# A change to a kernel

A Trainium2 kernel in Tile. Each change is traced through the code before it is run; then its result is given, and at the end why.

## The inputs

From the reference program:

~~~python
D_MODEL = 2048
BATCH = 1
SEQ = 256
DEPTH = 1
NORM_EPS = 1e-5
DILATED_CONFIGS = ((128, 1), (512, 4), (2048, 16))
N_ATTN_GROUPS = 3
ATTN_HEADS_PER_GROUP = 8
ATTN_HEAD_DIM = 128
ATTN_WIDTH = N_ATTN_GROUPS * ATTN_HEADS_PER_GROUP * ATTN_HEAD_DIM
ATTN_OUT_WIDTH = ATTN_HEADS_PER_GROUP * ATTN_HEAD_DIM
ATTN_BLOCK = 128
ROPE_DIMS = ATTN_HEAD_DIM // 4
ROPE_THETA = 500000.0
SSD_INNER = 2 * D_MODEL
SSD_HEAD_DIM = 64
SSD_HEADS = SSD_INNER // SSD_HEAD_DIM
SSD_GROUPS = 8
SSD_HEADS_PER_GROUP = SSD_HEADS // SSD_GROUPS
SSD_STATE = 128
SSD_CONV = 4
SSD_CHUNK = 128
SSD_CONV_CH = SSD_INNER + 2 * SSD_GROUPS * SSD_STATE
N_BRANCHES = 2
SPLIT_SIZES = (ATTN_WIDTH, ATTN_WIDTH, ATTN_WIDTH, ATTN_OUT_WIDTH, SSD_INNER, SSD_CONV_CH, SSD_HEADS, N_BRANCHES * D_MODEL)
D_IN_PROJ = sum(SPLIT_SIZES)
kernel_name = "hybrid_dilated_attn_ssd_gated_block"
_drawn_inputs = setup_inputs
def setup_inputs(seed: int = 0) -> dict:
    key = jax.random.key(seed)
    ks = jax.random.split(key, 16)
    f32 = jnp.float32
    x = jax.random.normal(ks[0], (BATCH, SEQ, D_MODEL), f32)
    positions = (jnp.arange(SEQ, dtype=jnp.int32)[None, :]
                 + jax.random.randint(ks[1], (BATCH, 1), 0, 4096, dtype=jnp.int32))
    norm_w = 1.0 + 0.02 * jax.random.normal(ks[2], (DEPTH, D_MODEL), f32)
    w_in = jax.random.normal(ks[3], (DEPTH, D_MODEL, D_IN_PROJ), f32) * D_MODEL ** -0.5
    conv_w = jax.random.normal(ks[4], (DEPTH, SSD_CONV, SSD_CONV_CH), f32) * SSD_CONV ** -0.5
    conv_b = 0.02 * jax.random.normal(ks[5], (DEPTH, SSD_CONV_CH), f32)
    dt0 = jnp.exp(jax.random.uniform(ks[6], (DEPTH, SSD_HEADS), f32, math.log(1e-3), math.log(1e-1)))
    dt_bias = dt0 + jnp.log(-jnp.expm1(-dt0))
    a_log = jnp.log(jax.random.uniform(ks[7], (DEPTH, SSD_HEADS), f32, 1.0, 16.0))
    d_skip = 1.0 + 0.02 * jax.random.normal(ks[8], (DEPTH, SSD_HEADS), f32)
    ssd_norm_w = 1.0 + 0.02 * jax.random.normal(ks[9], (DEPTH, SSD_INNER), f32)
    w_attn_br = jax.random.normal(ks[10], (DEPTH, ATTN_OUT_WIDTH, D_MODEL), f32) * ATTN_OUT_WIDTH ** -0.5
    w_ssd_br = jax.random.normal(ks[11], (DEPTH, SSD_INNER, D_MODEL), f32) * SSD_INNER ** -0.5
    gate_b = 0.02 * jax.random.normal(ks[12], (DEPTH, N_BRANCHES, D_MODEL), f32)
    w_out = jax.random.normal(ks[13], (DEPTH, D_MODEL, D_MODEL), f32) * D_MODEL ** -0.5
    final_norm_w = 1.0 + 0.02 * jax.random.normal(ks[14], (D_MODEL,), f32)
    return {"x": x, "positions": positions, "norm_w": norm_w, "w_in": w_in, "conv_w": conv_w,
            "conv_b": conv_b, "dt_bias": dt_bias, "a_log": a_log, "d_skip": d_skip,
            "ssd_norm_w": ssd_norm_w, "w_attn_br": w_attn_br, "w_ssd_br": w_ssd_br,
            "gate_b": gate_b, "w_out": w_out, "final_norm_w": final_norm_w}
def setup_inputs(seed=0):
    import zlib
    import numpy as np
    out = dict(_drawn_inputs(seed))
    spreads = {}
    factors = {'norm_w': 3.643,
     'conv_b': 15.256,
     'd_skip': 64.0,
     'ssd_norm_w': 28.891,
     'gate_b': 8.0,
     'final_norm_w': 7.75}
    for name, (base, spread) in spreads.items():
        noise = np.random.default_rng([zlib.crc32(name.encode()), seed]).standard_normal(out[name].shape)
        drawn = base * np.exp(spread * noise) if base else spread * noise
        out[name] = jnp.asarray(drawn.astype(out[name].dtype))
    for name, factor in factors.items():
        out[name] = (out[name] * factor).astype(out[name].dtype)
    return out
~~~

## The kernel

This version passes the check below.

~~~python
import math
from contextlib import ExitStack
import numpy as np
import concourse.bacc as bacc
import concourse.bass as bass
import concourse.tile as tile
from concourse import mybir
from concourse.bass_utils import run_bass_kernel_spmd
from concourse.masks import make_identity
from concourse._compat import with_exitstack
F32 = mybir.dt.float32
FR = mybir.dt.float32r
BF = mybir.dt.bfloat16
I32 = mybir.dt.int32
AF = mybir.ActivationFunctionType
OP = mybir.AluOpType
PSUM = bass.MemoryType.PSUM
P = 128
S = 256
DM = 2048
KT = DM // P
HEADS = 8
NG = 3
HD = 128
GROUPS = 8
GH = 8
SSD_HEADS = GROUPS * GH
ROT = 32
CONV = 4
EPS = 1e-5
SCALE = HD ** -0.5
NEG = -1e30
C1 = 6.28125
C2 = 1.93500518798828125e-3
C3 = 3.0133989639580249786376953125e-07
C4 = 2.0 * math.pi - C1 - C2 - C3
ROUND = 12582912.0
PI_LOW = 3.1415925
HALF = 2048.0
WARM = 14
@with_exitstack
def block_kernel(ctx: ExitStack, tc: tile.TileContext, a: dict, out: bass.AP):
    nc = tc.nc
    act, dve, pe, sp, pool = nc.scalar, nc.vector, nc.tensor, nc.sync, nc.gpsimd
    consts = ctx.enter_context(tc.tile_pool(name="consts", bufs=1))
    big = ctx.enter_context(tc.tile_pool(name="big", bufs=1))
    wts = ctx.enter_context(tc.tile_pool(name="wts", bufs=2))
    work = ctx.enter_context(tc.tile_pool(name="work", bufs=1))
    psum = ctx.enter_context(tc.tile_pool(name="psum", bufs=1, space=PSUM))
    cs_dram = nc.dram_tensor("cs_rows", (SSD_HEADS, S), F32, kind="Internal").ap()
    def ps(name, cols, bufs):
        return psum.tile([P, cols], F32, name=name, bufs=bufs)
    def ps_main():
        return ps("mm", 512, 4)
    def ps_tp():
        return ps("tp", 512, 2)
    def ps_o():
        return ps("po", 512, 1)
    def ps_sc():
        return ps("sc", 512, 1)
    def w_tile(name, cols, bufs):
        return work.tile([P, cols], F32, name=name, bufs=bufs)
    def g1():
        return w_tile("g1", 256, 5)
    def s1():
        return w_tile("s1", 256, 3)
    def small(name, eng=pool):
        t = consts.tile(list(a[name].shape), F32, name=name + "_sb")
        eng.dma_start(t, a[name])
        return t
    def every_row(dst, name, eng=pool):
        src = a[name]
        eng.dma_start(dst, bass.AP(tensor=src.tensor, offset=src.offset, ap=[[0, dst.shape[0]], [1, src.shape[1]]]))
    pending = []
    def step(n=2):
        for _ in range(n):
            if pending:
                try:
                    next(pending[0])
                except StopIteration:
                    pending.pop(0)
    def flush():
        while pending:
            step()
    def weights(src):
        cols = src.free_size()
        with tc.high_priority(offset=100000):
            raw = wts.tile([P, 1024], F32, name="raw", bufs=4)
            hi = wts.tile([P, 1024], FR, name="hi", bufs=4)
            lo = wts.tile([P, 1024], FR, name="lo", bufs=4)
            sp.dma_start(raw[:, :cols], src)
            act.copy(hi[:, :cols], raw[:, :cols])
            dve.tensor_sub(lo[:, :cols], raw[:, :cols], hi[:, :cols].bitcast(F32))
        return hi, lo
    def project(src, rhs, n=KT):
        step()
        pt = ps_main()
        for k in range(n):
            if k % 8 == 0:
                hi, lo = weights(src[:, k:k + 8].rearrange("p k c -> p (k c)"))
            w = slice(k % 8 * P, (k % 8 + 1) * P)
            pe.matmul(pt, hi[:, w], rhs[:, k].rearrange("p a t -> p (a t)"), start=k == 0, stop=False)
            pe.matmul(pt[:, :S], lo[:, w], rhs[:, k, 0], start=False, stop=k == n - 1)
        return pt
    def evac(dst, pt, scale=1.0, bias=None):
        tmp = g1()
        if bias is not None:
            act.activation(tmp, pt[:, S:], AF.Identity, bias=bias)
            dve.tensor_add(dst, pt[:, :S], tmp)
        elif scale != 1.0:
            act.mul(tmp, pt[:, S:], scale)
            dve.scalar_tensor_tensor(dst, pt[:, :S], scale, tmp, op0=OP.mult, op1=OP.add)
        else:
            act.copy(tmp, pt[:, S:])
            dve.tensor_add(dst, pt[:, :S], tmp)
    def silu_half(dst, half):
        th = g1()
        act.activation(th, half, AF.Tanh)
        dve.scalar_tensor_tensor(dst, th, 1.0, half, op0=OP.add, op1=OP.mult)
    def split(dst, src):
        act.copy(dst[:, 0], src)
        dve.tensor_sub(dst[:, 1], src, dst[:, 0].bitcast(F32))
    with tc.high_priority(offset=100000):
        nw = small("norm_w", sp)
    ones = consts.tile([P, P], F32, name="ones")
    dve.memset(ones, 1.0)
    ident = consts.tile([P, P], F32, name="ident")
    make_identity(nc, ident)
    warm = ps_main()
    for _ in range(WARM):
        pe.matmul(warm[:, :P], ones, ones, start=True, stop=True)
    xs = big.tile([P, KT, 2, S], FR, name="xs")
    xw = big.tile([P, KT, S], F32, name="xw", tag="ysum")
    xsq = big.tile([P, KT, S], F32, name="xsq", tag="oT")
    xu = big.tile([P, KT, 2, S], FR, name="xu", tag="ym")
    def load_x(i):
        k = slice(2 * i, 2 * i + 2)
        with tc.high_priority(offset=100000):
            sp.dma_start(xw[:, k], a["xT"][:, k])
        act.activation(xsq[:, k], xw[:, k], AF.Square)
        if i:
            pool.tensor_add(xsq[:, 0:2], xsq[:, 0:2], xsq[:, k])
        with tc.high_priority(offset=100000):
            for kk in range(2 * i, 2 * i + 2):
                dve.tensor_scalar(xw[:, kk], xw[:, kk], nw[:, kk:kk + 1], None, op0=OP.mult)
            act.copy(xu[:, k, 0], xw[:, k])
            dve.tensor_sub(xu[:, k, 1], xw[:, k], xu[:, k, 0].bitcast(F32))
    def rsqrt_mean(dst, total, n, tmp, tmp2):
        dve.tensor_scalar(tmp, total, 1.0 / n, EPS, op0=OP.mult, op1=OP.add)
        act.activation(tmp2, tmp, AF.Sqrt)
        dve.reciprocal(dst, tmp2)
        dve.tensor_mul(tmp2, dst, dst)
        dve.tensor_mul(tmp2, tmp2, tmp)
        dve.tensor_scalar(tmp2, tmp2, -0.5, 1.5, op0=OP.mult, op1=OP.add)
        dve.tensor_mul(dst, dst, tmp2)
    H = SSD_HEADS
    NV = NG * HD
    def apart(v):
        return v.rearrange("p (a h) -> p h a", h=2)
    def value_product(src, rhs, n, before=None):
        pv = [ps_main(), ps_main()]
        for kc in range(8):
            if before is not None:
                before(kc)
            hi, lo = weights(src[kc])
            for k in range(2):
                kk = kc * 2 + k
                w = slice(k * n, (k + 1) * n)
                x_hi, x_lo = apart(rhs[:, kk, 0]), apart(rhs[:, kk, 1])
                for t in range(2):
                    pe.matmul(pv[t][:, :n], x_hi[:, t], hi[:, w], start=kk == 0, stop=False)
                    pe.matmul(pv[t][:, :n], x_hi[:, t], lo[:, w], start=False, stop=False)
                    pe.matmul(pv[t][:, :n], x_lo[:, t], hi[:, w], start=False, stop=kk == KT - 1)
        return pv
    def values(pv, scale=1.0):
        v = w_tile("v", 2 * NV, 1).rearrange("p (t c) -> p t c", t=2)
        for t in range(2):
            act.mul(v[:, t], pv[t][:, :NV], scale if isinstance(scale, float) else scale[t])
        return v
    tok = consts.tile([P, 5, H], F32, name="tok")
    dt_b = consts.tile([P, H], F32, name="dt_b")
    every_row(dt_b, "dt_bias")
    a_neg = small("a_log")
    pv0 = value_product(a["w_v0"], xu, NV + H, before=load_x)
    pool.tensor_add(xsq[:, 0], xsq[:, 0], xsq[:, 1])
    tot = ps_o()
    for t in range(2):
        pe.matmul(tot[:, t:t + 1], apart(xsq[:, 0])[:, t], ones[:, :1], start=True, stop=True)
    rcol = work.tile([P, 6], F32, name="rcol")
    rsqrt_mean(rcol[:, 0:2], tot[:, 0:2], DM, rcol[:, 2:4], rcol[:, 4:6])
    rstd_ps = ps_tp()
    for t in range(2):
        pe.matmul(rstd_ps[:, t * P:(t + 1) * P], rcol[:, t:t + 1].to_broadcast([P, P]), ident, start=True, stop=True)
    rstd = w_tile("prev", 512, 1)[:, :S]
    act.copy(apart(rstd), rstd_ps[:, :S].rearrange("p (h a) -> p h a", h=2))
    def normalize():
        for i in range(4):
            k = slice(4 * i, 4 * i + 4)
            dve.tensor_mul(xw[:, k], xw[:, k], rstd[:, None, :].to_broadcast([P, 4, S]))
            act.copy(xs[:, k, 0], xw[:, k])
            dve.tensor_sub(xs[:, k, 1], xw[:, k], xs[:, k, 0].bitcast(F32))
            yield
    v0 = values(pv0, [rcol[:, 0:1], rcol[:, 1:2]])
    xv = w_tile("cb", S + P, 1)[:, :2 * H]
    for t in range(2):
        dve.scalar_tensor_tensor(xv[:, t * H:(t + 1) * H], pv0[t][:, NV:NV + H], rcol[:, t:t + 1], dt_b,
                                 op0=OP.mult, op1=OP.add)
    oT = big.tile([P, HEADS, 2, S], FR, name="oT", tag="oT")
    def step_sizes():
        scratch = w_tile("eight", GH * S, 1)
        e, r, s2, pol = (scratch[:, i * P:(i + 1) * P] for i in range(4))
        dve.scalar_tensor_tensor(e, xv, -1.0, xv, op0=OP.mult, op1=OP.max)
        act.activation(e, e, AF.Exp, scale=-1.0)
        dve.tensor_scalar(r, e, 2.0, None, op0=OP.add)
        dve.reciprocal(r, r)
        dve.tensor_mul(r, r, e)
        dve.tensor_mul(s2, r, r)
        dve.tensor_scalar(pol, s2, 2.0 / 15.0, None, op0=OP.mult)
        yield
        for n in (13, 11, 9, 7, 5, 3):
            dve.scalar_tensor_tensor(pol, pol, 2.0 / n, s2, op0=OP.add, op1=OP.mult)
        dve.scalar_tensor_tensor(pol, pol, 2.0, r, op0=OP.add, op1=OP.mult)
        dve.scalar_tensor_tensor(e, xv, 0.0, pol, op0=OP.max, op1=OP.add)
        act.activation(a_neg, a_neg, AF.Exp)
        dve.tensor_scalar(a_neg, a_neg, -1.0, None, op0=OP.mult)
        yield
        dp = ps_tp()
        for t in range(2):
            pe.transpose(dp[:H, t * P:(t + 1) * P], e[:, t * H:(t + 1) * H], ident)
        dt, cs, da, ex = (scratch[:H, 768 + i * S:768 + (i + 1) * S] for i in range(4))
        act.copy(apart(dt), dp[:H, :S].rearrange("p (h a) -> p h a", h=2))
        yield
        dve.tensor_scalar(da, dt, a_neg, None, op0=OP.mult)
        for c in range(2):
            ch = slice(c * P, (c + 1) * P)
            dve.tensor_tensor_scan(cs[:, ch], ones[:H], da[:, ch], 0.0, op0=OP.mult, op1=OP.add)
        pool.dma_start(cs_dram, cs)
        dve.tensor_scalar(ex[:, :P], cs[:, :P], -1.0, cs[:, P - 1:P], op0=OP.mult, op1=OP.add)
        yield
        t = ps_tp()
        for i, src in enumerate((dt[:, :P], dt[:, P:], cs[:, :P], cs[:, P:], ex[:, :P])):
            pe.transpose(t[:, i * H:(i + 1) * H], src, ident[:H, :H])
        act.copy(tok, t[:, :5 * H].rearrange("p (i h) -> p i h", h=H))
        yield
    def room(name):
        return consts.tile(list(a[name].shape), F32, name=name + "_sb")
    freq, sign, tri, conv_w, conv_b, d_col, ssd_nw, gate_b = late = [
        room(n) for n in ("inv_freq", "sign", "tri", "conv_w", "conv_b", "d_col", "ssd_norm_w", "gate_b")]
    mask = consts.tile([P, 2 * 512], BF, name="mask")
    def after_start(t):
        pool.tensor_copy(t, rcol[:, 0:1])
    def constants():
        mask_f = w_tile("cme", GH * P, 1)
        for t in (conv_w[:, 0, 0:1], conv_b[:, 0:1], mask_f[:, 0:1]):
            after_start(t)
        for t, n in zip(late, ("inv_freq", "sign", "tri", "conv_w", "conv_b", "d_col", "ssd_norm_w", "gate_b")):
            pool.dma_start(t, a[n])
        pool.dma_start(mask_f, a["mask"])
        yield
        act.mul(conv_w, conv_w, 0.5)
        act.mul(conv_b, conv_b, 0.5)
        act.copy(mask, mask_f)
        yield
    cosb = consts.tile([ROT, S], F32, name="cosb")
    sinb = consts.tile([ROT, S], F32, name="sinb")
    def angles():
        pi = work.tile([ROT, S], I32, name="pos_i", tag="za")
        every_row(pi, "pos")
        ang, n, nh = (s1()[:ROT] for _ in range(3))
        dve.tensor_copy(ang, pi)
        dve.tensor_scalar(ang, ang, freq, None, op0=OP.mult)
        dve.tensor_scalar(n, ang, 1.0 / (2.0 * math.pi), ROUND, op0=OP.mult, op1=OP.add)
        dve.tensor_scalar(n, n, ROUND, None, op0=OP.subtract)
        dve.tensor_scalar(nh, n, 1.0 / HALF, ROUND, op0=OP.mult, op1=OP.add)
        dve.tensor_scalar(nh, nh, ROUND, HALF, op0=OP.subtract, op1=OP.mult)
        dve.tensor_sub(n, n, nh)
        yield
        for c in (C1, C2, C3, C4):
            dve.scalar_tensor_tensor(ang, nh, -c, ang, op0=OP.mult, op1=OP.add)
            dve.scalar_tensor_tensor(ang, n, -c, ang, op0=OP.mult, op1=OP.add)
        dve.tensor_scalar(ang, ang, PI_LOW, -PI_LOW, op0=OP.min, op1=OP.max)
        act.activation(sinb, ang, AF.Sin)
        act.activation(cosb, ang, AF.Sin, scale=0.5)
        dve.tensor_scalar(sinb, sinb, sign, None, op0=OP.mult)
        dve.tensor_mul(cosb, cosb, cosb)
        dve.tensor_scalar(cosb, cosb, -2.0, 1.0, op0=OP.mult, op1=OP.add)
        yield
    sq_sum = consts.tile([P, S], F32, name="sq_sum")
    def ssd_stream(g):
        xbc = w_tile("six", 6 * S, 2).rearrange("p (i t) -> p i t", t=S)
        for i in range(6):
            ct = g * 4 + i if i < 4 else 32 + (i - 4) * GROUPS + g
            pt = project(a["w_xbc"][ct], xs)
            xc = work.tile([P, S + CONV - 1], F32, name="xc", bufs=2)
            dve.memset(xc[:, :CONV - 1], 0.0)
            evac(xc[:, CONV - 1:], pt)
            acc = g1()
            act.activation(acc, xc[:, CONV - 1:], AF.Identity, bias=conv_b[:, ct:ct + 1],
                           scale=conv_w[:, ct, CONV - 1:CONV])
            for j in range(CONV - 1):
                dve.scalar_tensor_tensor(acc, xc[:, j:j + S], conv_w[:, ct, j:j + 1], acc,
                                         op0=OP.mult, op1=OP.add)
            silu_half(xbc[:, i], acc)
        flush()
        zs = w_tile("four", 4 * S, 1).rearrange("p (i t) -> p i t", t=S)
        for i in range(4):
            pt = project(a["w_z"][8 + g * 4 + i], xs)
            zh = g1()
            evac(zh, pt, scale=0.5)
            silu_half(zs[:, i], zh)
        return xbc, zs
    def ssd_side(g, xbc, zs):
        hs = slice(g * GH, (g + 1) * GH)
        b, c = xbc[:, 4], xbc[:, 5]
        csb = w_tile("eight", GH * S, 1).rearrange("p (j t) -> p j t", t=S)
        pool.dma_start(csb, bass.AP(tensor=cs_dram.tensor, offset=cs_dram.offset + g * GH * S,
                                    ap=[[0, P], [S, GH], [1, S]]))
        cb_ps = ps_o()
        pe.matmul(cb_ps[:, :S], b[:, :P], c, start=True, stop=True)
        pe.matmul(cb_ps[:, S:S + P], b[:, P:], c[:, P:], start=True, stop=True)
        cb = w_tile("cb", S + P, 1)
        dve.tensor_mul(cb[:, :P], cb_ps[:, :P], tri)
        dve.tensor_mul(cb[:, S:], cb_ps[:, S:S + P], tri)
        act.copy(cb[:, P:S], cb_ps[:, P:S])
        yield
        xdt = w_tile("xdt", 2 * 512, 1).rearrange("p (c f) -> p c f", c=2)
        heads = lambda v: v.rearrange("p (j e) -> p j e", e=64)
        for ch in range(2):
            t = ps_tp()
            for i in range(4):
                pe.transpose(t[:, i * P:(i + 1) * P], xbc[:, i, ch * P:(ch + 1) * P], ident)
            dve.tensor_mul(heads(xdt[:, ch]), heads(t), tok[:, ch, hs, None].to_broadcast([P, GH, 64]))
            yield
        m1 = w_tile("cme", GH * P, 1).rearrange("p (j l) -> p j l", l=P)
        for dst, src, col, lo in ((m1, csb[:, :, P:], 3, S), (csb[:, :, :P], csb[:, :, :P], 2, 0),
                                  (csb[:, :, P:], csb[:, :, P:], 4, P)):
            for j in range(GH):
                bias = tok[:, col, g * GH + j:g * GH + j + 1]
                if col == 4:
                    act.activation(dst[:, j], src[:, j], AF.Exp, bias=bias)
                else:
                    act.activation(dst[:, j], src[:, j], AF.Relu, bias=bias, scale=-1.0)
            if col != 4:
                act.activation(dst, dst, AF.Exp, scale=-1.0)
            dve.tensor_mul(dst, dst, cb[:, None, lo:lo + P].to_broadcast([P, GH, P]))
            yield
        for i in range(4):
            y = ps_o() if i % 2 else ps_sc()
            for h in range(2):
                j = 2 * i + h
                e = slice(j * 64, (j + 1) * 64)
                rows = slice(h * 64, (h + 1) * 64)
                pe.matmul(y[rows, :S], xdt[:, 0, e], csb[:, j], start=True, stop=False)
                pe.matmul(y[rows, P:S], xdt[:, 1, e], m1[:, j], start=False, stop=True)
            ct = g * 4 + i
            yz = s1()
            dve.scalar_tensor_tensor(yz, xbc[:, i], d_col[:, ct:ct + 1], y[:, :S], op0=OP.mult, op1=OP.add)
            dve.tensor_mul(yz, yz, zs[:, i])
            if ct == 0:
                act.activation(sq_sum, yz, AF.Square)
            else:
                q = s1()
                act.activation(q, yz, AF.Square)
                dve.tensor_add(sq_sum, sq_sum, q)
            dst = ym[:, ct % KT]
            act.mul(dst[:, 0], yz, ssd_nw[:, ct:ct + 1])
            dve.scalar_tensor_tensor(dst[:, 1], yz, ssd_nw[:, ct:ct + 1], dst[:, 0].bitcast(F32),
                                     op0=OP.mult, op1=OP.subtract)
            yield
    swap = [(i + ROT // 2) % ROT for i in range(ROT)]
    def head_stream(h):
        src = xs if h else xu
        qk = w_tile("six", 6 * S, 2).rearrange("p (i t) -> p i t", t=S)
        for g in range(NG):
            for i, base in ((g, 0), (NG + g, NG * HEADS)):
                pt = project(a["w_qk"][base + g * HEADS + h], src)
                dst = qk[:, i].rearrange("p (h a) -> p h a", h=2)
                tmp = g1()
                act.copy(tmp, pt[:, S:])
                if h:
                    dve.tensor_add(dst, apart(pt[:, :S]), apart(tmp))
                else:
                    dve.tensor_add(tmp, pt[:, :S], tmp)
                    dve.tensor_mul(dst, apart(tmp), apart(rstd))
        flush()
        zh = g1()
        evac(zh, project(a["w_z"][h], src), scale=0.5)
        if h == 0:
            dve.tensor_mul(zh, zh, rstd)
        za = w_tile("za", S, 1)
        silu_half(za, zh)
        v = v0 if h == 0 else values(value_product(a["w_v"][h - 1], xs, NV))
        return qk, za, v
    def head_side(h, qk, za, v):
        both = w_tile("eight", GH * S, 1)
        sw = both[:ROT, :6 * S].rearrange("p (i t) -> p i t", t=S)
        rot = qk[:ROT]
        dve.stream_shuffle(sw, rot, swap)
        dve.tensor_mul(sw, sw, sinb[:, None, :].to_broadcast([ROT, 6, S]))
        dve.tensor_mul(rot, rot, cosb[:, None, :].to_broadcast([ROT, 6, S]))
        dve.tensor_add(rot, rot, sw)
        yield
        probs = w_tile("cme", 2 * 512, 1)
        pT = w_tile("xdt", 2 * 512, 1)
        o = ps_o()
        for t in range(2):
            tk = slice(t * P, (t + 1) * P)
            sc = ps_sc()
            pe.matmul(sc[:, :S], qk[:, 0, tk], qk[:, NG], start=True, stop=True)
            for g in (1, 2):
                pe.matmul(sc[:, (g + 1) * P:(g + 2) * P], qk[:, g, tk], qk[:, NG + g, tk], start=True, stop=True)
            p = probs[:, t * 512:(t + 1) * 512]
            st = work.tile([P, 4], F32, name="st", bufs=2)
            dve.tensor_tensor_reduce(p, sc, mask[:, t * 512:(t + 1) * 512], -SCALE, 3e38, op0=OP.add, op1=OP.min,
                                     accum_out=st[:, 0:1])
            act.activation(p, p, AF.Exp, bias=st[:, 0:1], scale=-1.0, accum_out=st[:, 1:2])
            dve.reciprocal(st[:, 2:3], st[:, 1:2])
            dve.tensor_scalar(p, p, st[:, 2:3], None, op0=OP.mult)
            yield
            tp = ps_tp()
            for i in range(4):
                pe.transpose(tp[:, i * P:(i + 1) * P], p[:, i * P:(i + 1) * P], ident)
            pt = pT[:, t * 512:(t + 1) * 512]
            act.copy(pt, tp)
            yield
        for t in range(2):
            for i, (kt, g) in enumerate(((0, 0), (1, 0), (t, 1), (t, 2))):
                pe.matmul(o[:, t * P:(t + 1) * P], v[:, kt, g * HD:(g + 1) * HD],
                          pT[:, t * 512 + i * P:t * 512 + (i + 1) * P], start=i == 0, stop=i == 3)
        oz = s1()
        dve.tensor_mul(apart(oz), o[:, :S].rearrange("p (h a) -> p h a", h=2), apart(za))
        split(oT[:, h], oz)
        yield
    def ssd_project(half):
        for m in range(KT):
            pt = project(a["w_ssd"][half, m], ym)
            tmp = g1()
            act.copy(tmp, pt[:, S:])
            if half:
                dve.tensor_add(ysum[:, m], ysum[:, m], tmp)
                dve.tensor_add(ysum[:, m], ysum[:, m], pt[:, :S])
            else:
                dve.tensor_add(ysum[:, m], pt[:, :S], tmp)
    def run_ssd(g):
        pending.append(ssd_side(g, *ssd_stream(g)))
    def run_head(h):
        pending.append(head_side(h, *head_stream(h)))
    pending += [normalize(), constants(), step_sizes(), angles()]
    run_head(0)
    ysum = big.tile([P, KT, S], F32, name="ysum", tag="ysum")
    ym = big.tile([P, KT, 2, S], FR, name="ym", tag="ym")
    for g in range(4):
        run_ssd(g)
    for h in range(1, 4):
        run_head(h)
    ssd_project(0)
    flush()
    for g in range(4, 8):
        run_ssd(g)
    for h in range(4, 8):
        run_head(h)
    flush()
    rs = consts.tile([P, S], F32, name="rs")
    tot2 = ps_o()
    pe.matmul(tot2[:, :S], ones, sq_sum, start=True, stop=True)
    rsqrt_mean(rs, tot2[:, :S], 2 * DM, g1(), g1())
    ssd_project(1)
    for m in range(KT):
        th = []
        for br in range(2):
            i = br * KT + m
            lg = g1()
            evac(lg, project(a["w_gate"][i], xs), bias=gate_b[:, i:i + 1])
            act.activation(lg, lg, AF.Tanh, scale=0.5)
            th.append(lg)
        ya = g1()
        evac(ya, project(a["w_attn"][m], oT, HEADS))
        dve.scalar_tensor_tensor(ya, th[0], 1.0, ya, op0=OP.add, op1=OP.mult)
        ys = ysum[:, m]
        dve.tensor_mul(ys, ys, rs)
        dve.scalar_tensor_tensor(ys, th[1], 1.0, ys, op0=OP.add, op1=OP.mult)
        dve.tensor_add(ya, ya, ys)
        act.mul(ym[:, m, 0], ya, 0.5)
        dve.scalar_tensor_tensor(ym[:, m, 1], ya, 0.5, ym[:, m, 0].bitcast(F32), op0=OP.mult, op1=OP.subtract)
    fw = w_tile("eight", DM, 1)
    every_row(fw, "final_norm_w")
    hres = big.tile([P, 2, DM], F32, name="hres", tag="ysum")
    ss = consts.tile([P, 2, 10], F32, name="ss")
    NB = 5
    edges = [0, 512, 1024, 1536, 1792, 2048]
    def out_block(nb, t, pt, xres):
        cols = slice(edges[nb], edges[nb + 1])
        n = cols.stop - cols.start
        dve.tensor_add(hres[:, t, cols], pt[:, :n], xres[:, t, :n])
        sqt = w_tile("prev", 512, 1)
        act.activation(sqt[:, :n], hres[:, t, cols], AF.Square, accum_out=ss[:, t, nb:nb + 1])
        dve.tensor_mul(hres[:, t, cols], hres[:, t, cols], fw[:, cols])
    def out_norm(t):
        rsqrt_mean(ss[:, t, 6:7], ss[:, t, 5:6], DM, ss[:, t, 7:8], ss[:, t, 8:9])
        for i in range(4):
            cols = slice(i * 512, (i + 1) * 512)
            if i % 2:
                act.mul(hres[:, t, cols], hres[:, t, cols], ss[:, t, 6:7])
            else:
                dve.tensor_scalar(hres[:, t, cols], hres[:, t, cols], ss[:, t, 6:7], None, op0=OP.mult)
            sp.dma_start(out[t * P:(t + 1) * P, cols], hres[:, t, cols])
    def residual(nb):
        n = edges[nb + 1] - edges[nb]
        xres = w_tile("cme", 4 * S, 1).rearrange("p (t c) -> p t c", t=2)
        pool.dma_start(xres[:, :, :n], a["x"].rearrange("(t p) d -> p t d", p=P)[:, :, edges[nb]:edges[nb + 1]])
        return xres
    for nb in range(NB - 1):
        n = edges[nb + 1] - edges[nb]
        xres = residual(nb)
        po = [ps_main(), ps_main()]
        per = 1024 // n
        for kk in range(KT):
            if kk % per == 0:
                hi, lo = weights(a[f"w_out{nb}"][kk // per])
            w = slice(kk % per * n, (kk % per + 1) * n)
            for t in range(2):
                tk = slice(t * P, (t + 1) * P)
                pe.matmul(po[t][:, :n], ym[:, kk, 0, tk], hi[:, w], start=kk == 0, stop=False)
                pe.matmul(po[t][:, :n], ym[:, kk, 0, tk], lo[:, w], start=False, stop=False)
                pe.matmul(po[t][:, :n], ym[:, kk, 1, tk], hi[:, w], start=False, stop=kk == KT - 1)
        for t in range(2):
            out_block(nb, t, po[t], xres)
    nb = NB - 1
    n = edges[nb + 1] - edges[nb]
    xres = residual(nb)
    wl = big.tile([P, 2, KT, n], FR, name="wl", tag="xs")
    for i in range(4):
        raw = wts.tile([P, 1024], F32, name="raw", bufs=4)
        sp.dma_start(raw, a[f"w_out{nb}"][i])
        k = slice(4 * i, 4 * i + 4)
        r3 = raw.rearrange("p (k c) -> p k c", k=4)
        act.copy(wl[:, 0, k], r3)
        dve.tensor_sub(wl[:, 1, k], r3, wl[:, 0, k].bitcast(F32))
    for t in range(2):
        tk = slice(t * P, (t + 1) * P)
        pt = ps_main()
        for kk in range(KT):
            pe.matmul(pt[:, :n], ym[:, kk, 0, tk], wl[:, 0, kk], start=kk == 0, stop=False)
            pe.matmul(pt[:, :n], ym[:, kk, 0, tk], wl[:, 1, kk], start=False, stop=False)
            pe.matmul(pt[:, :n], ym[:, kk, 1, tk], wl[:, 0, kk], start=False, stop=kk == KT - 1)
        out_block(nb, t, pt, xres)
        dve.tensor_reduce(ss[:, t, 5:6], ss[:, t, :NB], axis=mybir.AxisListType.X, op=OP.add)
        out_norm(t)
def layouts(x, positions, norm_w, w_in, conv_w, conv_b, dt_bias, a_log, d_skip, ssd_norm_w,
            w_attn_br, w_ssd_br, gate_b, w_out, final_norm_w):
    c = np.ascontiguousarray
    x, w = np.asarray(x)[0], np.asarray(w_in)[0]
    def blocks(cols):
        return c(cols.reshape(KT, P, -1, P).transpose(2, 1, 0, 3))
    sizes = (3072, 3072, 3072, 1024, 4096, 6144, SSD_HEADS, 2 * DM)
    q0, k0, v0, za0, zs0, xbc0, dt0, g0 = np.cumsum((0,) + sizes[:-1]).tolist()
    wv = w[:, v0:za0].reshape(8, 2, P, NG, HEADS, HD).transpose(4, 0, 2, 1, 3, 5).reshape(HEADS, 8, P, 2, NG * HD)
    wdt = w[:, dt0:g0].reshape(8, 2, P, SSD_HEADS).transpose(0, 2, 1, 3)
    def per_channel(v):
        return c(np.asarray(v).reshape(-1, P).T)
    key = np.arange(P)
    order = np.arange(S).reshape(-1, 2).T.reshape(-1)
    def mask(half):
        t = order[half * P:(half + 1) * P]
        d = t[:, None] - order[None, :]
        e = t[:, None] - t[None, :]
        rows = [np.where((d >= 0) & (d <= 128), 0.0, NEG)]
        rows += [np.where((e >= 0) & (e % dil == 0), 0.0, NEG) for dil in (4, 16)]
        return np.concatenate(rows, 1).astype(np.float32)
    half = ROT // 2
    freq = (500000.0 ** (-np.arange(half) / half)).astype(np.float32)
    wo = np.asarray(w_out)[0]
    edges = [0, 512, 1024, 1536, 1792, 2048]
    blocks_out = {}
    for i in range(5):
        n = edges[i + 1] - edges[i]
        blocks_out[f"w_out{i}"] = c(wo[:, edges[i]:edges[i + 1]].reshape(-1, 1024 // n, P, n).transpose(0, 2, 1, 3)
                                    .reshape(-1, P, 1024))
    return {
        **blocks_out,
        "xT": c(x.T.reshape(KT, P, S).transpose(1, 0, 2)),
        "x": c(x),
        "pos": c(np.asarray(positions).reshape(1, S)[:, order]),
        "norm_w": per_channel(np.asarray(norm_w)[0]),
        "w_qk": blocks(w[:, q0:v0]),
        "w_v0": c(np.concatenate([wv[0], wdt], -1).reshape(8, P, -1)),
        "w_v": c(wv[1:].reshape(HEADS - 1, 8, P, -1)),
        "w_z": blocks(w[:, za0:xbc0]),
        "w_xbc": blocks(w[:, xbc0:dt0]),
        "w_gate": blocks(w[:, g0:]),
        "conv_w": c(np.asarray(conv_w)[0].reshape(CONV, -1, P).transpose(2, 1, 0)),
        "conv_b": per_channel(np.asarray(conv_b)[0]),
        "dt_bias": np.asarray(dt_bias).reshape(1, -1),
        "a_log": np.asarray(a_log).reshape(-1, 1),
        "d_col": per_channel(np.repeat(np.asarray(d_skip)[0], 64)),
        "ssd_norm_w": per_channel(np.asarray(ssd_norm_w)[0]),
        "w_attn": c(np.asarray(w_attn_br)[0].reshape(HEADS, P, KT, P).transpose(2, 1, 0, 3)),
        "w_ssd": c(np.asarray(w_ssd_br)[0].reshape(2, KT, P, KT, P).transpose(0, 3, 2, 1, 4)),
        "gate_b": per_channel(np.asarray(gate_b)[0]),
        "final_norm_w": np.asarray(final_norm_w).reshape(1, DM),
        "tri": (key[None, :] >= key[:, None]).astype(np.float32),
        "mask": np.concatenate([mask(0), mask(1)], 1),
        "inv_freq": np.concatenate([freq, freq])[:, None].astype(np.float32),
        "sign": np.repeat(np.array([-1.0, 1.0], np.float32), half)[:, None],
    }
def build(arrays):
    nc = bacc.Bacc("TRN2", target_bir_lowering=False, num_devices=1)
    a = {n: nc.dram_tensor(n, v.shape, mybir.dt.from_np(v.dtype), kind="ExternalInput").ap()
         for n, v in arrays.items()}
    out = nc.dram_tensor("out", (S, DM), F32, kind="ExternalOutput").ap()
    with tile.TileContext(nc) as tc:
        block_kernel(tc, a, out)
    return nc
def kernel(**inputs):
    arrays = layouts(**inputs)
    nc = build(arrays)
    r = run_bass_kernel_spmd(nc, [arrays], core_ids=[0])
    return np.asarray(r.results[0]["out"]).reshape(1, S, DM)
~~~

## The check

Each version is built for the chip and then run in the instruction-level simulator with its race detector on. The run must end, and the outputs must be finite and agree with the reference within bounds. A version can fail by a data race, a semaphore race, a deadlock, NaN or inf, wrong values, a read of memory that it has not written, or a refusal by the build. The simulator fills memory that was never written with NaN and refuses most reads of bytes that still belong to an earlier tile. Tile gives a tile its slot at its first write; tiles of one tag take their slots in the order in which the code first writes them, while other ready work may be reordered; a deadlock over slots is found when the kernel is built.

## Change 1, to the kernel above

~~~diff
--- before.py
+++ after.py
@@ -188,12 +188,15 @@
         pe.matmul(tot[:, t:t + 1], apart(xsq[:, 0])[:, t], ones[:, :1], start=True, stop=True)
     rcol = work.tile([P, 6], F32, name="rcol")
     rsqrt_mean(rcol[:, 0:2], tot[:, 0:2], DM, rcol[:, 2:4], rcol[:, 4:6])
-    rstd_ps = ps_tp()
-    for t in range(2):
-        pe.matmul(rstd_ps[:, t * P:(t + 1) * P], rcol[:, t:t + 1].to_broadcast([P, P]), ident, start=True, stop=True)
     rstd = w_tile("prev", 512, 1)[:, :S]
-    act.copy(apart(rstd), rstd_ps[:, :S].rearrange("p (h a) -> p h a", h=2))
+    def rstd_rows():
+        t = ps_tp()
+        for i in range(2):
+            pe.matmul(t[:, i * P:(i + 1) * P], rcol[:, i:i + 1].to_broadcast([P, P]), ident, start=True, stop=True)
+        act.copy(apart(rstd), t[:, :S].rearrange("p (h a) -> p h a", h=2))
     def normalize():
+        yield
+        yield
         for i in range(4):
             k = slice(4 * i, 4 * i + 4)
             dve.tensor_mul(xw[:, k], xw[:, k], rstd[:, None, :].to_broadcast([P, 4, S]))
@@ -224,6 +227,7 @@
         act.activation(a_neg, a_neg, AF.Exp)
         dve.tensor_scalar(a_neg, a_neg, -1.0, None, op0=OP.mult)
         yield
+        yield
         dp = ps_tp()
         for t in range(2):
             pe.transpose(dp[:H, t * P:(t + 1) * P], e[:, t * H:(t + 1) * H], ident)
@@ -236,6 +240,8 @@
             dve.tensor_tensor_scan(cs[:, ch], ones[:H], da[:, ch], 0.0, op0=OP.mult, op1=OP.add)
         pool.dma_start(cs_dram, cs)
         dve.tensor_scalar(ex[:, :P], cs[:, :P], -1.0, cs[:, P - 1:P], op0=OP.mult, op1=OP.add)
+        yield
+        yield
         yield
         t = ps_tp()
         for i, src in enumerate((dt[:, :P], dt[:, P:], cs[:, :P], cs[:, P:], ex[:, :P])):
@@ -301,7 +307,8 @@
                 dve.scalar_tensor_tensor(acc, xc[:, j:j + S], conv_w[:, ct, j:j + 1], acc,
                                          op0=OP.mult, op1=OP.add)
             silu_half(xbc[:, i], acc)
-        flush()
+        if g:
+            flush()
         zs = w_tile("four", 4 * S, 1).rearrange("p (i t) -> p i t", t=S)
         for i in range(4):
             pt = project(a["w_z"][8 + g * 4 + i], xs)
@@ -374,6 +381,8 @@
         for g in range(NG):
             for i, base in ((g, 0), (NG + g, NG * HEADS)):
                 pt = project(a["w_qk"][base + g * HEADS + h], src)
+                if h == 0 and i == 0:
+                    rstd_rows()
                 dst = qk[:, i].rearrange("p (h a) -> p h a", h=2)
                 tmp = g1()
                 act.copy(tmp, pt[:, S:])
@@ -399,7 +408,8 @@
         dve.tensor_mul(sw, sw, sinb[:, None, :].to_broadcast([ROT, 6, S]))
         dve.tensor_mul(rot, rot, cosb[:, None, :].to_broadcast([ROT, 6, S]))
         dve.tensor_add(rot, rot, sw)
-        yield
+        for _ in range(4):
+            yield
         probs = w_tile("cme", 2 * 512, 1)
         pT = w_tile("xdt", 2 * 512, 1)
         o = ps_o()
@@ -417,12 +427,16 @@
             dve.reciprocal(st[:, 2:3], st[:, 1:2])
             dve.tensor_scalar(p, p, st[:, 2:3], None, op0=OP.mult)
             yield
+            yield
+        for t in range(2):
+            p = probs[:, t * 512:(t + 1) * 512]
             tp = ps_tp()
             for i in range(4):
                 pe.transpose(tp[:, i * P:(i + 1) * P], p[:, i * P:(i + 1) * P], ident)
             pt = pT[:, t * 512:(t + 1) * 512]
             act.copy(pt, tp)
             yield
+        yield
         for t in range(2):
             for i, (kt, g) in enumerate(((0, 0), (1, 0), (t, 1), (t, 2))):
                 pe.matmul(o[:, t * P:(t + 1) * P], v[:, kt, g * HD:(g + 1) * HD],
@@ -445,8 +459,9 @@
         pending.append(ssd_side(g, *ssd_stream(g)))
     def run_head(h):
         pending.append(head_side(h, *head_stream(h)))
-    pending += [normalize(), constants(), step_sizes(), angles()]
+    pending += [normalize(), angles(), constants()]
     run_head(0)
+    pending.append(step_sizes())
     ysum = big.tile([P, KT, S], F32, name="ysum", tag="ysum")
     ym = big.tile([P, KT, 2, S], FR, name="ym", tag="ym")
     for g in range(4):
~~~

### Trace

1. The diff, in order.
 - `rstd_ps` goes away. `rstd_rows()` now takes a `tp` PSUM tile, runs two matmuls from `rcol` and copies into `rstd` (tag `prev`).
 - `normalize` gains two leading `yield`s.
 - `step_sizes` gains one `yield` before the `dp` transposes and two before the `tok` transposes (tags `eight`, `tp`, `cb`; `tok`, `cs_dram`).
 - `ssd_stream` flushes only `if g` (tags `six`, `four`).
 - `head_stream` calls `rstd_rows()` once, when `h == 0 and i == 0`.
 - `head_side` yields four times after the rotation and twice per score trip. The transposes move to a second loop over `probs` (`cme`, `xdt`, `tp`), with one more `yield` after it.
 - `pending` becomes `[normalize(), angles(), constants()]`, and `step_sizes()` is appended after `run_head(0)`.

2. Is `rstd` written before `normalize` reads it? Each `project` begins with `step()`, which is two `next` calls on `pending[0]`. In `head_stream(0)` the first project makes calls 1 and 2, which hit the two new `yield`s. `rstd_rows()` is then issued. Project 2 makes calls 3 and 4, the i=0 and i=1 trips, and these read `rstd` after its write. The `dve.tensor_mul(dst, apart(tmp), apart(rstd))` for i=0 also follows the call. `i` is 0 only for g=0, since the other values are NG+g, so there is one call. This place closes.

3. Operands of `rstd_rows`: the matmuls use SBUF operands and a PSUM output, as the removed lines did. Each is a start-and-stop group on its own 128 columns of one bank. The second start clears bits over the bank but not data, per the Trainium skill on PSUM, and nothing accumulates afterwards. `act.copy` then reads PSUM. Legal.

4. The reordered `pending` list, counted call by call. Calls 3 to 6 are the four trips of `normalize`. Project 4 begins with call 7, which ends `normalize` and pops it, and call 8, which starts `angles`. Project 5 makes call 9 (second part of `angles`) and call 10 (its end). Project 6 makes call 11 (first part of `constants`) and call 12 (second part). The flush then ends `constants`.

5. What does `angles` read that `constants` writes? Call 8 runs `dve.tensor_scalar(ang, ang, freq, None, op0=OP.mult)`. Call 9 runs `dve.tensor_scalar(sinb, sinb, sign, None, op0=OP.mult)`. Both names come from `freq, sign, tri, ... = late = [room(n) for n in (...)]`, and `room` only returns `consts.tile(...)`; it issues no DMA. The one loop that fills them is in `constants`: `pool.dma_start(t, a[n])` over `late`, in call 11.

6. Could another line write `freq` earlier? `small` is used for `norm_w` and `a_log` only. `after_start` touches `conv_w`, `conv_b` and `mask_f` only. `every_row` serves `dt_bias`, `pos` and `final_norm_w`. No write of `freq` precedes call 8, and none of `sign` precedes call 9.

7. Could the scheduler move the DMA ahead of the read? Dependencies follow the traced order: the read at call 8 comes first and the DMA at call 11 is a later write of the same bytes, so it is ordered behind the read. In the before version the list was `[normalize(), constants(), step_sizes(), angles()]`, where the loads came first. After the change, `freq` is read with no writer before it, on every schedule. If that read were let through, the NaN fill would enter `ang`; the min/max clamp and the Sin follow it, and `sinb` and `cosb` would be built from wrong angles.

8. Slot view of the same fault: a tile takes its slot at its first write, and the first write of `freq` comes after its first read. The read therefore refers to a tile that holds no slot yet. Whether this is refused as an unwritten read or appears as a wait on a slot is builder behaviour not shown; the root is a read of unwritten memory.

9. Does the late `step_sizes` deliver `tok` and `cs_dram` in time? After `run_head(0)`, `pending` is `[head_side(0), step_sizes]`. `ssd_stream(0)` has ten projects, so 20 calls. `head_side(0)` has 4+4+2+1+1 = 12 yields, hence 13 calls. That leaves 7 calls for `step_sizes`, the fifth of which issues the `cs_dram` DMA. Its eighth call writes `tok` in the first project of `ssd_stream(1)`. `ssd_side(0)` sits behind it in the list, so its reads of `tok`, of `csb` from `cs_dram`, and its reuse of tag `cb` (held by `xv`) all follow. This closes.

10. Tags with the deferred flush. `six` has two slots: `qk` of head 0, `xbc` of ssd 0, then `xbc` of ssd 1, first written after `project` 1 of `ssd_stream(1)`. All 13 calls of `head_side(0)` are already issued by then. `eight` goes `both`, `scratch`, `csb`, each finished before the next. `cme` goes `mask_f`, then `probs`, with `constants` drained by the flush in `head_stream(0)`. `za` goes `pos_i`, then `za`, likewise after that flush. `ym` reuses the slot of `xu`, and its first write is in `ssd_side(0)`, after head 0's projections. `conv_w` and `conv_b` are scaled before `ssd_stream(0)`. No cycle here.

11. The split loops in `head_side`: `p` is re-sliced from `probs` by t, so each transpose reads its own half, written in the first loop. `st` has two slots and each is finished within its own trip. `pT` is complete for both t before the `o` matmuls. This closes.

12. Weighing: steps 2, 3, 9, 10 and 11 hold. The swapped order of `angles()` and `constants()` is certain on every schedule, because `freq` and then `sign` are read before the only line that fills them. It is met in head 0's fourth project. The forecast is a read of memory that was never written; a slot deadlock, or NaN carried onward, is the less likely form of the same fault.

Verdict before the run: it reads memory that it has not written, or goes out of bounds (chance of passing: 3 in 100).

### Result

The version read memory that it had not written, or went out of bounds.

~~~text
RuntimeError: Attempt to read data for sbuf tensor inv_freq_sb_324 (id: 45) accessed memory that's uninitialized
~~~

## Trying a fix

Step 5 found this fault: `inv_freq_sb` in the message is the tile bound to `freq`, read by `angles` before `constants` loads it. The repair must issue `constants` first, which also fills `sign`; swapping the two list entries keeps the late `step_sizes`.

~~~diff
--- before.py
+++ after.py
@@ -460,5 +460,5 @@
     def run_head(h):
         pending.append(head_side(h, *head_stream(h)))
-    pending += [normalize(), angles(), constants()]
+    pending += [normalize(), constants(), angles()]
     run_head(0)
     pending.append(step_sizes())
~~~

Call 8 now issues the loads, call 9 the scaling, and calls 11 and 12 the two parts of `angles`, so `freq` and `sign` are filled before their reads. Both generators still end by the flush in `head_stream(0)`, before `head_side(0)` uses `mask`, `sinb` and `cosb`. Tags `cme` and `za` keep their order. The remaining risk is a fault in the late `step_sizes` that the early stop hid; the recounted calls show none. Chance of passing: 92 in 100.

The patched version passed the check.

The run confirms that the swapped list passes the check and cures the fault; the patched version was not run on a chip. It gives up only the early place of `angles()`, and `step_sizes()` stays late. "The repair must issue `constants` first" is too strong: loading `freq` and `sign` ahead of call 8 would also fill them. The pass shows no further fault in the simulator.

## Why change 1 failed

The rule comes from the message and the printed code: for most reads, the part of a tile that is read must be written by a line traced before that read, because Tile takes dependencies from the traced order and a later DMA is only a later write. The earlier list protected these lines by placing `constants()` ahead of `angles()`.

The results on a chip would be unreliable too (not run): nothing in the code makes the multiply wait for the load, so the angles would be formed from whatever bytes lay there.

The trace in hindsight. The forecast was right, and steps 5 to 7 decided it. The recount agrees with steps 4 and 9 for the failing version: calls 8 to 10 for `angles`, 11 and 12 for `constants`, 13 calls for `head_side(0)`, 7 left of 20 for `step_sizes`, the `cs_dram` DMA on its fifth and `tok` on its eighth.

Step 2's reason for the single call is incomplete: besides the values `NG + g`, `i` also takes 1 and 2, and it is still 0 only once. Step 8 left open how a tile read before its first write is treated; the message settles that the kernel built and the simulator refused the read. Step 7's NaN path was not run. The patched version keeps the other edits, so its pass supports the closings of steps 2, 3, 9, 10 and 11 in the simulator. The second unwritten read, of `sign`, is gone there.

To carry over. When generators in a work list are reordered, count the `next` calls and check that each tile a generator reads is filled by a line traced earlier, since a tile declared apart from its load, as `freq` is here, has no writer until that load is traced.
